# A change to a kernel

A Trainium2 kernel in raw Bass. Each change is traced through the code before it is run; then its result is given, and at the end why.

## The inputs

From the reference program:

~~~python
D_MODEL = 1024
BATCH = 1
SEQ = 512
DEPTH = 2
N_MIXERS = 2
EPS = 1e-6
LRU_WIDTH = 1280
LRU_BLOCKS = 10
LRU_BLOCK_W = LRU_WIDTH // LRU_BLOCKS
LRU_CONV = 4
LRU_C = 8.0
N_HEADS = 16
HEAD_DIM = 64
N_KV = 4
GROUP = N_HEADS // N_KV
N_BRANCH = 3
CMP_BLOCK = 32
CMP_STRIDE = 16
CMP_HIDDEN = 256
SEL_BLOCK = 64
N_SELECT = 8
WINDOW = 512
Q_BLOCK = 64
FORCED_BONUS = 1e4
NEG = -1e30
Q_COLS = N_HEADS * HEAD_DIM
KV_COLS = 2 * N_KV * HEAD_DIM
NSA_IN = Q_COLS + N_BRANCH * KV_COLS + N_BRANCH * N_HEADS
D_FF = 3072
FFN_CONV = 3
GRID_W = 64
Q_BLOCK_2 = 128
N_BRANCHES = 4
BRANCH_WIDTH = 256
A_Q_HEADS = 4
A_KV_HEADS = 2
A_HEAD_DIM = 64
ROPE_THETA = 10000.0
SSM_HEADS = 4
SSM_HEAD_DIM = 64
SSM_GROUPS = 2
SSM_STATE = 128
SSM_CONV = 5
SSM_CHUNK = 128
DIFF_HEADS = 4
DIFF_QK_DIM = 32
DIFF_V_DIM = 64
REL_BUCKETS = 32
REL_MAX_DIST = 128
SGU_GROUPS = 4
SGU_GROUP_DIM = 64
SGU_CHUNK = 128
N_EXPERTS = 16
EC_CAPACITY = 2
D_FF_EXPERT = 1024
PLE_DIM = 256
IN_WIDTH = sum(IN_SIZES)
def setup_inputs(seed=0):
    out = dict(first_inputs(seed))
    for name, value in second_inputs(seed + 1).items():
        if name != "x":
            out[name + "_2"] = value
    return out
def setup_inputs(seed=0):
    import zlib
    import numpy as np
    out = dict(_drawn_inputs(seed))
    spreads = {}
    factors = {'nsa_cmp_b1': 4.101,
     'g_qnorm_2': 8.0,
     'g_knorm_2': 8.0,
     'conv_b_2': 2.722,
     'd_skip_2': 4.017,
     'lambda_q2_2': 3.868,
     'lambda_k2_2': 5.006,
     'g_sgu_2': 2.762,
     'b_spatial_2': 2.82,
     'g_ple_2': 4.461}
    for name, (base, spread) in spreads.items():
        noise = np.random.default_rng([zlib.crc32(name.encode()), seed]).standard_normal(out[name].shape)
        drawn = base * np.exp(spread * noise) if base else spread * noise
        out[name] = __import__('jax').numpy.asarray(drawn.astype(out[name].dtype))
    for name, factor in factors.items():
        out[name] = (out[name] * factor).astype(out[name].dtype)
    return out
~~~

## The kernel

This version passes the check below. Parts that the changes do not touch are left out, as marked.

~~~python
from contextlib import ExitStack, contextmanager
import numpy as np
import concourse.bass as bass
from concourse import mybir
F32 = mybir.dt.float32
U32 = mybir.dt.uint32
F32R = mybir.dt.float32r
ALU = mybir.AluOpType
ACT = mybir.ActivationFunctionType
X = mybir.AxisListType.X
P = 128
TOK = 512
TT = TOK // P
D = 1024
# ... lines 15 to 18 left out
LRU_N = LRU_W // P
# ... lines 20 to 22 left out
FF_N = FF // P
FF_K = 3
HEADS, KV, GROUP, HD = 16, 4, 4, 64
CMP, STRIDE, CMP_HID = 32, 16, 256
N_CMP = (TOK - CMP) // STRIDE + 1
SC_W = 32
LAYERS = 2
BW = 256
NB = 4
SSM_H, SSM_K = 4, 5
DIFF_D = 32
BUCKETS = 32
# ... lines 35 to 41 left out
SPAN = TOK + 3 * P
def param_columns():
# ... lines 44 to 51 left out
    at, out = 0, {}
    for name, n in widths:
        out[name] = (at, n)
        at += n
    return out, at
def const_tables():
    p = np.arange(P)[:, None]
    eye = np.eye(P)
    tables = {
        "ident": eye,
        "flip": eye[::-1],
# ... lines 63 to 69 stand in the diff
    tables["dist"] = np.where(tables["dist"] > 0, NEG, tables["dist"])
    t = (P * np.arange(TT)[None, :, None] + p[:, :, None])
# ... lines 72 to 78 stand in the diff
    tables["rows8"] = np.stack([np.tile((p == r), (1, P)) for r in range(8)], 1).reshape(P, -1)
    tok = np.arange(TOK)
    d = np.arange(P) % 64
    freq = np.float32(10000.0) ** (-np.arange(0, 32, 2, dtype=np.float32) / np.float32(32))
    pos = np.where((d < 32)[:, None], (tok // 64)[None, :], (tok % 64)[None, :]).astype(np.float32)
    ang = pos * freq[d % 16][:, None]
    tables["cos"], tables["sin"] = np.cos(ang), np.sin(ang)
    turn = np.zeros((P, P))
    for m in range(P):
        turn[m + 16 if m % 32 < 16 else m - 16, m] = -1.0 if m % 32 < 16 else 1.0
    tables["turn"] = turn
    at, cols, parts = 0, {}, []
    for name, a in tables.items():
        a = np.asarray(a, np.float32)
        cols[name] = (at, a.shape[1])
        parts.append(a)
        at += a.shape[1]
    return cols, np.ascontiguousarray(np.concatenate(parts, 1))
def bucket_table():
    rel = np.arange(-(TOK - 1), TOK)
    half, exact = BUCKETS // 2, BUCKETS // 4
    r = np.abs(rel)
    large = exact + (np.log(np.maximum(r, 1).astype(np.float32) / exact) / np.float32(np.log(128 / exact))
                     * (half - exact)).astype(np.int32)
# ... lines 103 to 108 left out
        self.source, self.first, self.slots, self.width = source, first, slots, width
        self.units = source.shape[0]
        self.before = None
class Steps:
    def __init__(self, eng, sem):
        self.eng, self.sem, self.n, self.trip = eng, sem, 0, None
    def count(self, ins):
        self.n += 1
        ins.then_inc(self.sem, 1)
    def wait(self):
        self.eng.wait_ge(self.sem, self.n if self.trip is None else self.trip + self.n)
    def __call__(self, ins):
        self.count(ins)
        self.wait()
    @contextmanager
    def loop(self, start, end, per):
        with self.eng.Fori(start, end) as i:
            before = self.n
            self.trip = (i - start) * per
            yield i
            assert self.n == before + per, (self.n, before, per)
        self.trip = None
        self.n = before + per * (end - start)
def build(nc, io):
    pcol, n_par = param_columns()
    ccol, const = const_tables()
# ... lines 135 to 137 left out
    def sbuf(name, shape, dt=F32, parts=False):
# ... lines 139 to 141 left out
        return whole.enter_context(nc.sbuf_tensor(name, shape, dt))
    XT = sbuf("XT", [P, KD, TOK])
    HT = sbuf("HT", [P, KD, TOK], parts=True)
    RING = sbuf("RING", [P, 8, SLOT_W], parts=True)
    AR = sbuf("AR", [P, 24 * TOK], parts=True)
    WK = sbuf("WK", [P, 20 * TOK], parts=True)
    PAR = sbuf("PAR", [P, n_par])
    CST = sbuf("CST", [P, n_const])
    SM = sbuf("SM", [P, 512])
    PS = whole.enter_context(nc.psum_tensor("PS", [P, 8, TOK], F32))
    def par(name, i=0, n=1):
        at, _ = pcol[name]
        return PAR[:, bass.ds(at + i, n)]
    def cst(name, a=0, n=None):
        at, w = ccol[name]
        n = w - a if n is None else n
        return CST[:, at + a:at + a + n]
    def ar(chunk, n=1):
        return AR[:, chunk * TOK:(chunk + n) * TOK]
    def wk(chunk, n=1):
        return WK[:, chunk * TOK:(chunk + n) * TOK]
    def arc(chunk):
        return AR[:, bass.ds(chunk * TOK, TOK)]
    def bank(b, a=0, n=TOK):
        return PS[:, b, a:a + n]
# ... lines 167 to 171 left out
    def stage(names):
# ... lines 173 to 181 left out
                def _(pool):
                    for x in old:
                        pool.sem_clear(x)
# ... lines 185 to 191 left out
        w.before = [fills[w.first + j] for j in range(w.slots)]
# ... lines 193 to 203 left out
    NORM = " squared summed mean deviation inverse normed"
    SPLIT = " x_high x_low w_high w_split"
# ... lines 206 to 219 left out
    def norm_dve(dve, s, gain, at=0, out=HT, highs=None, lows=None):
# ... lines 221 to 235 left out
        return bass.AP(tensor=rounded[ap.tensor.name], offset=ap.offset, ap=ap.ap)
# ... lines 237 to 261 left out
    def in_unit(w, j, b, high, xs, k0=0, ready=None):
        for k, (x_high, x_low) in enumerate(xs):
            if ready:
                ready(k)
            at = slice((k0 + k) * P, (k0 + k + 1) * P)
            mm = three(bank(b), high[j % 2][:, at], slot(w, j)[:, at], x_high, x_low, k == 0, k == len(xs) - 1)
        return mm
    def out_stage(w, src, following):
# ... lines 270 to 272 left out
        with stage("used highs lows banked added") as (block, s):
            @block.sync
            def _(sp):
                if following:
                    following(sp)
                stream(sp, w, s["used"])
# ... lines 279 to 288 left out
            def _(pe):
                def unit(i, j, u):
                    first, final = isinstance(i, int) and u == 0, isinstance(i, int) and u == w.units - 1
                    pe.wait_ge(s["lows"], 2 * u + 2)
                    for m in range(KD):
                        at = slice(m * P, (m + 1) * P)
# ... lines 295 to 301 left out
            def _(act):
                def unit(i, j, u):
                    arrived(act, w, j, i)
                    if not isinstance(i, int) or u >= 2:
                        act.wait_ge(s["used"], u - 1)
                    high_part(XH[j % 2], src(u)).then_inc(s["highs"], 1)
                    high_part(WH[j % 2], slot(w, j)).then_inc(s["highs"], 1)
                unit_loop(act, unit)
# ... lines 310 to 325 left out
        def _(sp):
            sp.dma_start(XT[:, :, :], io["xT"].rearrange("p (k t) -> p k t", k=KD)).then_inc(s["x"], 16)
            sp.dma_start(PAR[:, :], io["params"]).then_inc(s["par"], 16)
            sp.dma_start(CST[:, :], io["const"]).then_inc(s["const"], 16)
            prefetch(sp, lru_in)
            sp.wait_ge(s["x"], 16)
            sp.wait_ge(s["par"], 16)
            sp.wait_ge(s["const"], 16)
# ... lines 334 to 343 left out
        step(v.scalar_tensor_tensor(out=out, in0=out, scalar=2.0, in1=tmp, op0=ALU.mult, op1=ALU.mult))
# ... lines 345 to 350 left out
    with stage("used multiplied gates x_copied conv root2 gated y_free g_free dve_step" + NORM
               + SPLIT + " e_ready decays r_i s_a y_gelu root padded z_ready") as (block, s):
        @block.sync
        def _(sp):
            prefetch(sp, lru_out)
            stream(sp, lru_in, s["used"])
# ... lines 357 to 384 left out
        def _(pool):
            split_weights(pool, s, lru_in, WH, s["multiplied"], D)
        @block.scalar
        def _(act):
# ... lines 389 to 396 left out
            def copy(n, j):
                act.wait_ge(s["multiplied"], 2 * n + 1)
                if not isinstance(n, int) or n >= 2:
                    act.wait_ge(s["conv"], n - 1)
                nc.scalar.activation(XB[j][:, LRU_K - 1:], bank(j), ACT.Copy).then_inc(s["x_copied"], 1)
# ... lines 402 to 427 left out
        def _(dve):
            v = nc.vector
            step = Steps(dve, s["dve_step"])
# ... lines 431 to 441 left out
            def conv(n, j):
# ... lines 443 to 445 left out
                for k in range(1, LRU_K):
                    ins = v.scalar_tensor_tensor(out=XC[j], in0=XB[j][:, k:k + TOK], scalar=cw(k), in1=XC[j],
# ... lines 448 to 474 left out
    def ffn(l, following):
# ... lines 476 to 480 left out
        with stage("used a_copied conv gelu gated b_free dve_step padded" + NORM + SPLIT) as (block, s):
            @block.sync
            def _(sp):
                prefetch(sp, ff_out[l])
                stream(sp, w, s["used"])
# ... lines 486 to 498 left out
            def _(pool):
                split_weights(pool, s, w, WH, s["used"])
            @block.scalar
            def _(act):
# ... lines 503 to 505 left out
                with act.Fori(0, FF_N // 2) as i:
                    for j in range(2):
# ... lines 508 to 511 left out
                        nc.scalar.activation(CV[j], CV[j], ACT.Gelu_apprx_tanh,
                                             bias=par("ffn_cb", l * FF_N + n)).then_inc(s["gelu"], 1)
# ... lines 514 to 517 left out
                step = Steps(dve, s["dve_step"])
# ... lines 519 to 539 left out
    ATT = " scored maxed exped weighed turned copied summed_v dve_step q_ready o_copied"
    MAXED, TURNED, COPIED, SUMMED = 2, 3, 1, 2
    SB = [wk(2 * b, 2).rearrange("p (m n) -> p m n", m=2) for b in range(3)]
    PT = [wk(6 + 2 * b, 2).rearrange("p (m n) -> p m n", m=2) for b in range(2)]
    NM, RS, RC, CO = ([SM[:, at + 2 * b:at + 2 * b + 2] for b in range(3)]
                      for at in (480, 488, 496, 504))
    class Item:
        def __init__(self, scores, width, shift, weigh, values, outs, first, final):
            self.scores, self.width, self.shift, self.weigh = scores, width, shift, weigh
            self.values, self.outs, self.first, self.final = values, outs, first, final
            self.rows = min(width, P)
    def att_pe(pe, s, items, before):
        def score(n):
            pe.wait_ge(s["maxed"], before + n + 1)
            for m, (q, k) in enumerate(items[n].scores):
                mm = nc.tensor.matmul(bank(2 * (n % 2) + m, 0, items[n].width), q, k, start=True, stop=True)
            mm.then_inc(s["scored"], 1)
        def turn(n):
# ... lines 558 to 566 left out
        def values(n):
            x = items[n]
            pe.wait_ge(s["copied"], before + n + 1 + COPIED)
            blocks = len(x.values[0])
            for kb in range(blocks):
                for m, out in enumerate(x.outs):
                    mm = nc.tensor.matmul(out, x.values[m][kb], PT[n % 2][0:x.rows, m, kb * P:kb * P + P],
                                          start=x.first and kb == 0, stop=x.final and kb == blocks - 1)
            mm.then_inc(s["summed_v"], 1)
# ... lines 576 to 584 left out
    def att_act(act, s, items, before):
        def exps(n):
            act.wait_ge(s["maxed"], before + n + 1 + MAXED)
            for m in range(2):
                buf = SB[n % 3][:, m, 0:items[n].width]
                nc.scalar.activation(buf, buf, ACT.Exp, bias=NM[n % 3][:, m:m + 1],
                                     accum_out=RS[n % 3][:, m:m + 1]).then_inc(s["exped"], 1)
        def copy(n):
            x = items[n]
            act.wait_ge(s["turned"], before + n + 1 + TURNED)
            act.wait_ge(s["summed_v"], before + n + 1)
            maps, w = len(x.values), len(x.values[0]) * P
            nc.scalar.activation(PT[n % 2][0:x.rows, 0:maps, 0:w], PS[0:x.rows, 6:6 + maps, 0:w],
                                 ACT.Copy).then_inc(s["copied"], 1)
        exps(0)
        for n in range(len(items)):
            if n + 1 < len(items):
                exps(n + 1)
            copy(n)
    def att_dve(dve, s, step, items, before):
        def shift(n):
            x = items[n]
            dve.wait_ge(s["scored"], before + n + 1)
            dve.wait_ge(s["turned"], before + n + 1)
            for ins in x.shift(SB[n % 3][:, :, 0:x.width], PS[:, 2 * (n % 2):2 * (n % 2) + 2, 0:x.width]):
                step.count(ins)
            step.wait()
            nc.vector.tensor_reduce(NM[n % 3], SB[n % 3][:, :, 0:x.width], X, ALU.max, negate=True).then_inc(s["maxed"], 1)
        shift(0)
        for n in range(len(items)):
            if n + 1 < len(items):
                shift(n + 1)
            dve.wait_ge(s["exped"], 2 * (before + n + 1))
            step(nc.vector.reciprocal(RC[n % 3], RS[n % 3]))
            for ins in items[n].weigh(step, SB[n % 3][:, :, 0:items[n].width], RC[n % 3], CO[n % 3]):
                ins.then_inc(s["weighed"], 1)
    nsa_v = Weights(io["nsa_v"], 4, 4, D)
    nsa_w1 = Weights(io["nsa_w1"], 0, 4, D)
    nsa_out = Weights(io["nsa_out"], 4, 2, D)
    VT = ar(16, 4).rearrange("p (t c) -> p t c", t=TT)
    GT = SM[:, 0:TT * 48].rearrange("p (t c) -> p t c", t=TT)
    WG = wk(10)[:, 0:KD * 48]
# ... lines 627 to 633 stand in the diff
            sp.dma_start(WG, io["nsa_gate"]).then_inc(s["g_w"], 16)
            sp.dma_start(W2, io["nsa_w2"]).then_inc(s["w2"], 16)
            stream(sp, nsa_in, s["in_proj"])
            sp.wait_ge(s["w2"], 16)
        @block.tensor
        def _(pe):
            norm_pe(pe, s)
            with pe.Fori(0, 4) as i:
                for j in range(4):
                    n = i * 4 + j
                    pe.wait_ge(s["w_split"], n + 1)
                    pe.wait_ge(s["free"], n + 1)
                    in_unit(nsa_in, j, j, WH, list(zip(XH, XL)), 0,
                            None if j else lambda k: pe.wait_ge(s["x_low"], k + 1)).then_inc(s["in_proj"], 1)
            for u in range(4):
                arrived(pe, nsa_v, u)
                for t in range(TT):
                    for k in range(KD):
                        mm = nc.tensor.matmul(bank(4 + u, t * P, P), HT[:, k, t * P:(t + 1) * P],
                                              slot(nsa_v, u)[:, k * P:(k + 1) * P], start=(k == 0), stop=(k == KD - 1))
                mm.then_inc(s["v_in"], 1)
            pe.wait_ge(s["g_w"], 16)
            pe.wait_ge(s["free"], 17)
            for t in range(TT):
                for k in range(KD):
                    mm = nc.tensor.matmul(bank(0, t * 48, 48), HT[:, k, t * P:(t + 1) * P], WG[:, k * 48:(k + 1) * 48],
                                          start=(k == 0), stop=(k == KD - 1))
            mm.then_inc(s["gate_in"], 1)
        @block.gpsimd
        def _(pool):
            split_weights(pool, s, nsa_in, WH, s["in_proj"])
        @block.scalar
        def _(act):
# ... lines 667 to 673 stand in the diff
                        act.wait_ge(s["in_proj"], n + 1)
                        nc.scalar.activation(arc(n), bank(j), ACT.Copy, scale=scale).then_inc(s["free"], 1)
            act.wait_ge(s["gate_in"], 1)
            nc.scalar.activation(GT, bank(0, 0, TT * 48).rearrange("p (t c) -> p t c", t=TT),
                                 ACT.Sigmoid).then_inc(s["gates"], 1)
        @block.vector
        def _(dve):
            norm_dve(dve, s, "nsa_g", highs=XH, lows=XL)
            for u in range(4):
# ... lines 683 to 694 stand in the diff
            prefetch(sp, nsa_w1)
            prefetch(sp, nsa_out)
            stream(sp, nsa_w1, s["used"])
        @block.vector
        def _(dve):
            for v in range(2):
                for h in range(2):
                    for q in range(2):
                        rows = slice(64 * q, 64 * q + 64)
                        for a in range(2):
                            for odd in range(2):
                                src = ar(8 + 2 * v + h)[rows].rearrange("p (c l o) -> p o l c", l=STRIDE // 2, o=2)
                                at, _ = pcol["cmp_pos"]
                                first = at + v * CMP + a * STRIDE
                                pos = PAR[rows, first + odd:first + STRIDE:2].unsqueeze(2).to_broadcast([64, STRIDE // 2, N_CMP])
                                nc.vector.tensor_tensor(BLK[64 * odd:64 * odd + 64, v, a * 8:a * 8 + 8, q, h, :],
                                                        src[:, odd, :, a:a + N_CMP], pos, ALU.add).then_inc(s["blocks"], 1)
            nc.vector.memset(HID, 0.0).then_inc(s["padded"], 1)
            dve.wait_ge(s["k_in"], 1)
            for q in range(2):
                nc.vector.tensor_copy(KC[64 * q:64 * q + 64],
# ... lines 716 to 722 stand in the diff
                pe.wait_ge(s["blocks"], 16 * v + 16)
                for u in range(4):
                    arrived(pe, nsa_w1, u, v)
                    for l4 in range(4):
                        l = 4 * u + l4
                        mm = nc.tensor.matmul(bank(v, 0, CMP_HID)[0:ROWS], BLK[:, v, l].rearrange("p q h c -> p (q h c)"),
                                              slot(nsa_w1, u)[:, l4 * CMP_HID:(l4 + 1) * CMP_HID],
                                              start=(l == 0), stop=(l == CMP // 2 - 1))
                    mm.then_inc(s["used"], 1)
            for v in range(2):
                pe.wait_ge(s["hidden"], v + 1)
                for h in range(2):
                    mm = nc.tensor.transpose(bank(4 + 2 * v + h, 0, ROWS), HBLK[v][:, h * P:(h + 1) * P],
                                             cst("ident")[0:ROWS, 0:ROWS])
                mm.then_inc(s["turned"], 1)
            pe.wait_ge(s["act_in"], 4)
            for q in range(2):
                for h in range(2):
                    mm = nc.tensor.matmul(bank(q, 0, 2 * SC_W), W2[:, h * P:(h + 1) * P],
# ... lines 742 to 750 stand in the diff
            act.wait_ge(s["padded"], 1)
            for v in range(2):
                act.wait_ge(s["used"], 4 * (v + 1))
                nc.scalar.activation(HBLK[v], bank(v, 0, CMP_HID)[0:ROWS], ACT.Copy).then_inc(s["hidden"], 1)
            for v in range(2):
                act.wait_ge(s["turned"], v + 1)
                for h in range(2):
# ... lines 758 to 828 stand in the diff
    ffn(1, lambda sp: prefetch(sp, mix_in[0]))
    mix_v = [Weights(io["mix_v"][l], 4, 3, D) for l in range(LAYERS)]
    branch = [Weights(io["branch"][l], 0, 4, SLOT_W) for l in range(LAYERS)]
    mix_out = [Weights(io["mix_out"][l], 4, 2, D) for l in range(LAYERS)]
    ple_w = [Weights(io["ple"][l], 4, 4, SLOT_W) for l in range(LAYERS)]
    rows_dram = nc.dram_tensor("bias_rows", (4, 2 * TOK), F32, kind="Internal").ap()
    bias_dram = nc.dram_tensor("bias_tables", (P, 7 * TOK), F32, kind="Internal").ap()
    AQ, AK, CQ, CK, SZ, SX, SBm, SCm, DU = 0, 2, 3, 5, 7, 9, 11, 13, 15
    VM = ar(17, 5).rearrange("p (t c) -> p t c", t=TT)
    CV_, DV = P, 3 * P
    DT = ar(22)[0:8]
    BR = 12
    WDT = SM[:, 384:384 + KD * 8]
    def head_norm_pe(pe, s, n, b):
        pe.wait_ge(s["hn_squared"], n + 1)
        nc.tensor.matmul(bank(b), cst("ones64"), wk(10), start=True, stop=True).then_inc(s["hn_summed"], 1)
    def head_norm_act(act, s, n, src):
        nc.scalar.activation(wk(10), src, ACT.Square).then_inc(s["hn_squared"], 1)
        act.wait_ge(s["hn_mean"], n + 1)
        nc.scalar.activation(wk(11), wk(11), ACT.Sqrt).then_inc(s["hn_root"], 1)
    def head_norm_dve(dve, s, step, n, b, out, src, gain):
        dve.wait_ge(s["hn_summed"], n + 1)
        nc.vector.tensor_scalar(wk(11), bank(b), 1.0 / 64, EPS, ALU.mult, ALU.add).then_inc(s["hn_mean"], 1)
        dve.wait_ge(s["hn_root"], n + 1)
        step(nc.vector.reciprocal(wk(11), wk(11)))
        step(nc.vector.scalar_tensor_tensor(out=out, in0=src, scalar=gain, in1=wk(11), op0=ALU.mult, op1=ALU.mult))
    HEAD_NORM = " hn_squared hn_summed hn_mean hn_root"
    def mix_project(l):
# ... lines 857 to 859 left out
        with stage("used_v in_proj free dt_w rest_in v_in v_out dt_out" + NORM + SPLIT) as (block, s):
            @block.sync
            def _(sp):
                prefetch(sp, wv)
                sp.dma_start(WDT, io["mix_dt"][l]).then_inc(s["dt_w"], 16)
                stream(sp, w, s["in_proj"])
                stream(sp, wv, s["used_v"])
            @block.tensor
            def _(pe):
                norm_pe(pe, s)
                with pe.Fori(0, 4) as i:
                    for j in range(4):
                        n = i * 4 + j
                        pe.wait_ge(s["w_split"], n + 1)
                        pe.wait_ge(s["free"], n + 1)
                        in_unit(w, j, j, WH, list(zip(XH, XL)), 0,
                                None if j else lambda k: pe.wait_ge(s["x_low"], k + 1)).then_inc(s["in_proj"], 1)
                pe.wait_ge(s["free"], 20)
# ... lines 878 to 900 left out
            def _(pool):
                split_weights(pool, s, w, WH, s["in_proj"])
            @block.scalar
            def _(act):
                act.sem_inc(s["free"], 4)
# ... lines 906 to 917 left out
            def _(dve):
                norm_dve(dve, s, "mix_g", l * KD, highs=XH, lows=XL)
                for u in range(5):
                    dve.wait_ge(s["v_in"], u + 1)
                    nc.vector.tensor_copy(VM[:, :, u * P:(u + 1) * P],
                                          bank((4, 5, 6, 7, 1)[u]).rearrange("p (t c) -> p t c", t=TT)).then_inc(s["v_out"], 1)
    def grouped(l):
        chunks = [AQ, AQ + 1, AK]
        with stage("turned_in rotated_in o_out att_ready" + ATT + HEAD_NORM) as (block, s):
            items = []
            for c in range(2):
                for t in range(TT):
                    def shift(dst, src):
                        return [nc.vector.tensor_copy(dst, src)]
                    def weigh(step, p, rc, co):
                        return [nc.vector.tensor_scalar(p[:, m], p[:, m], rc[:, m:m + 1], None, ALU.mult)
                                for m in range(2)]
                    halves = [slice(0, 64), slice(64, 128)]
# ... lines 936 to 940 left out
            def _(sp):
                prefetch(sp, branch[l])
# ... lines 943 to 947 left out
                    nc.tensor.matmul(bank(3 + n), cst("turn"), ar(chunks[n]), start=True, stop=True).then_inc(s["rotated_in"], 1)
                pe.wait_ge(s["att_ready"], 3)
                pe.sem_inc(s["turned"], TURNED)
                pe.sem_inc(s["summed_v"], SUMMED)
# ... lines 952 to 954 left out
                act.sem_inc(s["copied"], COPIED)
# ... lines 956 to 965 left out
                step = Steps(dve, s["dve_step"])
# ... lines 967 to 978 left out
                dve.sem_inc(s["maxed"], MAXED)
# ... lines 980 to 983 left out
    def ssm_prepare(l):
        CB = [WK[:, 9 * TOK + b * (TOK + 4):9 * TOK + (b + 1) * (TOK + 4)] for b in range(2)]
        AC = SM[0:8, 100:104]
        with stage("padded copied_in conv silu act_step a_ready e_ready sums steps_t x_t out_t dve_step") as (block, s):
# ... lines 988 to 1001 left out
            def _(dve):
                v = nc.vector
                step = Steps(dve, s["dve_step"])
# ... lines 1005 to 1017 left out
                v.tensor_tensor_scan(FS, ones, DA, 0.0, ALU.mult, ALU.add).then_inc(s["sums"], 1)
                v.tensor_tensor_scan(BS[:, ::-1], ones, DA[:, ::-1], 0.0, ALU.mult, ALU.add).then_inc(s["sums"], 1)
                for n in range(6):
# ... lines 1021 to 1023 left out
                    for k in range(1, SSM_K):
                        ins = v.scalar_tensor_tensor(out=ar(SX + n), in0=CB[n % 2][:, k:k + TOK], scalar=cw(k),
# ... lines 1026 to 1042 left out
                        mm = nc.tensor.transpose(bank(0, (w * TT + t) * 8, 8), rows[:, t * P:(t + 1) * P], cst("ident")[0:8, 0:8])
# ... lines 1044 to 1047 left out
                        mm = nc.tensor.transpose(bank(1 + c, t * P, P), ar(SX + c)[:, t * P:(t + 1) * P], cst("ident"))
                mm.then_inc(s["x_t"], 1)
    def ssm_scan(l):
        n_of = lambda h, sb: h * TT + sb
        exps = lambda n: sum(4 - (m % TT in (0, TT - 1)) for m in range(n + 1))
# ... lines 1053 to 1057 left out
        with stage("rows_in rows_out g_in masked exped weighted y_in gated gate_z dve_step squared summed mean root normed free_e"
# ... lines 1059 to 1088 left out
            def _(act):
                for h in range(SSM_H):
# ... lines 1091 to 1094 left out
                    for sb in range(TT):
# ... lines 1096 to 1104 left out
                        if sb:
                            nc.scalar.activation(EX[b][:, 0:sb * P], RW[h % 2][1][:, 0:sb * P], ACT.Exp,
                                                 bias=bwd).then_inc(s["exped"], 1)
# ... lines 1108 to 1117 left out
                step = Steps(dve, s["dve_step"])
# ... lines 1119 to 1129 left out
                    dve.wait_ge(s["exped"], exps(n))
# ... lines 1131 to 1147 left out
                dve.wait_ge(s["exped"], exps(SSM_H * TT - 1))
# ... lines 1149 to 1154 left out
    BIAS = ar(7, 7).rearrange("p (h m) -> p h m", h=4)
# ... lines 1156 to 1181 left out
            def _(dve):
                dve.wait_ge(s["rows"], 1)
                nc.vector.tensor_copy(wk(2, 2)[0:4], PS[0:4, 0:2].rearrange("p b n -> p (b n)")).then_inc(s["copied"], 1)
                for n in range(8):
                    dve.wait_ge(s["flipped"], n + 1)
                    nc.vector.tensor_copy(wk(4, 7)[:, n * HALF:(n + 1) * HALF], bank(n, 0, HALF)).then_inc(s["out_copied"], 1)
# ... lines 1188 to 1196 left out
                        def shift(dst, src, bias=bias):
                            return [nc.vector.scalar_tensor_tensor(out=dst, in0=src, scalar=DIFF_D ** -0.5, in1=bias,
                                                                   op0=ALU.mult, op1=ALU.add)]
                        def weigh(step, p, rc, co):
                            step(nc.vector.tensor_tensor(co[:, 1:2], rc[:, 1:2], LAM[:, 3:4], ALU.mult))
                            step(nc.vector.tensor_scalar(p[:, 1], p[:, 1], co[:, 1:2], None, ALU.mult))
                            return [nc.vector.scalar_tensor_tensor(out=p[:, 0], in0=p[:, 0], scalar=rc[:, 0:1], in1=p[:, 1],
                                                                   op0=ALU.mult, op1=ALU.subtract)]
# ... lines 1205 to 1210 left out
            def _(sp):
                sp.dma_start(ar(7, 7), bias_dram).then_inc(s["bias"], 16)
# ... lines 1213 to 1216 left out
                pe.sem_inc(s["turned"], TURNED)
                pe.sem_inc(s["summed_v"], SUMMED)
# ... lines 1219 to 1226 left out
                act.sem_inc(s["copied"], COPIED)
# ... lines 1228 to 1236 left out
                step = Steps(dve, s["dve_step"])
# ... lines 1238 to 1244 left out
                dve.sem_inc(s["maxed"], MAXED)
# ... lines 1246 to 1253 left out
            def _(sp):
                sp.dma_start(WS, io["spatial"][l]).then_inc(s["ws"], 16)
                sp.dma_start(BSP, io["spatial_b"][l]).then_inc(s["bs"], 16)
# ... lines 1257 to 1300 left out
        X = [HT[:, k] for k in range(KD)] + [wk(BR + k) for k in range(2 * NB)]
# ... lines 1302 to 1304 left out
            def _(sp):
                prefetch(sp, mix_out[l])
                stream(sp, w, s["gates_in"])
# ... lines 1308 to 1319 left out
            def _(pool):
                split_weights(pool, s, w, WH, s["gates_in"])
# ... lines 1322 to 1334 left out
                dve.sem_inc(s["free"], NB)
# ... lines 1336 to 1338 left out
                step = Steps(dve, s["dve_step"])
# ... lines 1340 to 1343 left out
                        v.tensor_tensor(PR[j], SG[j], bank(4 + j), ALU.mult).then_inc(s["free"], 1)
# ... lines 1345 to 1350 left out
    def route(l, pw):
# ... lines 1352 to 1354 left out
        MX, SU = SM[:, 320:324], SM[:, 324:328]
        AT = wk(18)[0:EXPERTS]
        VALS, IDF = wk(19)[0:EXPERTS, 0:CAP], wk(19)[0:EXPERTS, CAP:2 * CAP]
        IDX = wk(19)[0:EXPERTS, 2 * CAP:3 * CAP].bitcast(U32)
        with stage("w_in logits act_exp aff_t tok_t tok_out aff_ready picked sel_in sel_out rows_in hots dve_step" + NORM) as (block, s):
            @block.sync
            def _(sp):
                sp.dma_start(WR, io["router"][l]).then_inc(s["w_in"], 16)
                for j in range(MOE_R):
                    sp.dma_start(ar(4 * j, 4), io["moe"][l, j]).then_inc(moe_filled[j], 16)
                prefetch(sp, ple_w[l])
                sp.wait_ge(s["w_in"], 16)
# ... lines 1367 to 1382 left out
                            mm = nc.tensor.transpose(bank(2 + n % 4, k * P, P), HT[:, 4 * half + k, t * P:(t + 1) * P], cst("ident"))
# ... lines 1384 to 1386 left out
                    mm = nc.tensor.transpose(bank(1, t * P, P)[0:EXPERTS], AF3[:, t], cst("ident"))
# ... lines 1388 to 1395 left out
                    mm = nc.tensor.matmul(bank(e // 8, (e % 8) * CAP, CAP), cst("ident")[0:EXPERTS, e:e + 1].to_broadcast([EXPERTS, P]),
                                          IDF, start=True, stop=True)
# ... lines 1398 to 1411 left out
                step = Steps(dve, s["dve_step"])
# ... lines 1413 to 1439 left out
        before = 16 * UN // MOE_R * PAIRS * l
        XE = HT[:, 0:2].rearrange("p a t -> p (a t)").rearrange("p (k c) -> p k c", k=KD)
        HID = HT[:, 2:4]
# ... lines 1443 to 1553 left out
            def _(sp):
                sp.dma_start(PE_, io["pT"][l]).then_inc(s["p_in"], 16)
                if following:
                    following(sp)
                stream(sp, w, s["gates_in"])
# ... lines 1559 to 1571 left out
            def _(pool):
                split_weights(pool, s, w, WH, s["gates_in"])
# ... lines 1574 to 1589 left out
                dve.sem_inc(s["free"], 4)
# ... lines 1591 to 1598 left out
                        v.tensor_tensor(PR[j], SG[j], bank(4 + j), ALU.mult).then_inc(s["free"], 1)
# ... lines 1600 to 1604 left out
        def _(pe):
            norm_pe(pe, s)
        @block.scalar
        def _(act):
            norm_act(act, s)
        @block.vector
        def _(dve):
            norm_dve(dve, s, "final1_g", 0, XT)
# ... lines 1613 to 1627 left out
        def _(pe):
            norm_pe(pe, s)
        @block.scalar
        def _(act):
            norm_act(act, s)
        @block.vector
        def _(dve):
            norm_dve(dve, s, "final_g")
        @block.sync
        def _(sp):
            sp.wait_ge(s["normed"], KD)
            sp.dma_start(io["out"].rearrange("p (k t) -> p k t", k=KD), HT[:, :, :]).then_inc(s["stored"], 16)
            sp.wait_ge(s["stored"], 16)
# ... lines 1641 to 1653 left out
    gate = a["lru_gate_w"][0].transpose(1, 2, 0, 3).reshape(LRU_N, P, 2 * P)
# ... lines 1655 to 1664 left out
    def put(name, value, rows=P):
        at, w = cols[name]
# ... lines 1667 to 1686 left out
    w2 = a["nsa_cmp_w2"][0].reshape(2, 2, P, HD)
# ... lines 1688 to 1694 left out
    two = range(LAYERS)
# ... lines 1696 to 1710 left out
        gate = in_units(a["w_branch_gate_2"][l]).reshape(NB, KD, P, D)
# ... lines 1712 to 1724 left out
    for at, name in enumerate(("w_exp_gate_2", "w_exp_up_2", "w_exp_down_2")):
# ... lines 1726 to 1766 left out
~~~

## The check

Each version is built for the chip and then run in the instruction-level simulator with its race detector on. The run must end, and the outputs must be finite and agree with the reference within bounds. A version can fail by a data race, a semaphore race, a deadlock, NaN or inf, wrong values, a read of memory that it has not written, or a refusal by the build. The simulator fills memory that was never written with NaN and refuses most reads of bytes that still belong to an earlier tile. The race detector takes semaphore waits and drains, with what follows from them, as order. Queue order serves between TensorE's matmuls and transposes, except in the row-tile case below; on another engine it does not order a compute instruction's write after an earlier compute instruction's read, whatever the distance. It also counts as data races, when nothing orders them, two engines on one PSUM bank and 32-partition quadrant, reads included; two matmuls from different row tiles of one tiling mode into one bank and quadrant; and two Pool instructions in which different Q7 cores both read or both write the same 16 partitions, the cores being counted from each operand's start partition. A wait on an engine's compute instruction covers its earlier compute instructions. Most reads of SBUF or PSUM bytes last written under another tensor's name are refused, padding included.

## Change 1, to the kernel above

~~~diff
--- before.py
+++ after.py
@@ -63,7 +63,7 @@
         "ones": np.ones((P, P)),
         "ones64": (p // 64 == np.arange(P)[None, :] // 64).astype(float),
         "dist": np.arange(SPAN)[None, :] - 3 * P - p,
-        "slope": np.tile(2.0 ** (-8.0 * np.arange(1, HEADS + 1) / HEADS), (P, 1)),
+        "slope": np.tile(-2.0 ** (-8.0 * np.arange(1, HEADS + 1) / HEADS), (P, 1)),
         "tok": np.tile(np.arange(TOK, dtype=float), (P, 1)),
         "tok_p": np.arange(P)[:, None] + P * np.arange(TT)[None, :],
     }
@@ -72,7 +72,7 @@
     c = np.arange(SC_W)[None, None, :]
     seen = (c * STRIDE + CMP - 1 <= t) & (c < N_CMP)
     tables["cdist"] = np.where(seen, -(t - (c * STRIDE + (CMP - 1) / 2)), NEG).reshape(P, -1)
-    tables["cseen"] = seen.astype(float).reshape(P, -1)
+    tables["cany"] = seen.any(2).astype(float)
     q = np.arange(P)[None, :]
     tables["after"] = np.where(p > q, NEG, 0.0)
     tables["before"] = np.where(p < q, NEG, 0.0)
@@ -627,7 +627,7 @@
     W2 = wk(11)
     WH = [ar(20, 2), ar(22, 2)]
     XH, XL = [wk(k) for k in range(KD)], [wk(12 + k) for k in range(KD)]
-    with stage("in_proj free v_in g_w w2 gate_in v_out gates" + NORM + SPLIT) as (block, s):
+    with stage("in_proj free v_in g_w w2 gate_in v_out gates gates_seen" + NORM + SPLIT) as (block, s):
         @block.sync
         def _(sp):
             prefetch(sp, nsa_v)
@@ -667,7 +667,7 @@
             act.sem_inc(s["free"], 4)
             norm_act(act, s)
             split_act(act, s, XH)
-            for half, scale in ((0, HD ** -0.5), (1, 1.0)):
+            for half, scale in ((0, -HD ** -0.5), (1, 1.0)):
                 with act.Fori(2 * half, 2 * half + 2) as i:
                     for j in range(4):
                         n = i * 4 + j
@@ -683,12 +683,16 @@
                 dve.wait_ge(s["v_in"], u + 1)
                 nc.vector.tensor_copy(VT[:, :, u * P:(u + 1) * P],
                                       bank(4 + u).rearrange("p (t c) -> p t c", t=TT)).then_inc(s["v_out"], 1)
+            dve.wait_ge(s["gates"], 1)
+            nc.vector.tensor_tensor(GT[:, :, 0:HEADS], GT[:, :, 0:HEADS],
+                                    cst("cany").unsqueeze(2).to_broadcast([P, TT, HEADS]), ALU.mult
+                                    ).then_inc(s["gates_seen"], 1)
     ROWS = KV * N_CMP
     BLK = wk(0, 8)[:, 0:CMP * ROWS].rearrange("p (v l q h c) -> p v l q h c", v=2, l=CMP // 2, q=2, h=2)
     HBLK = [wk(12 + v)[0:ROWS, 0:CMP_HID] for v in range(2)]
     HID = wk(8, 1).rearrange("p (v h q g c) -> p v h q g c", v=2, h=2, q=2, g=2)
     KC = SM[:, 192:192 + 2 * SC_W].rearrange("p (h c) -> p h c", h=2)
-    VC = wk(19)[0:SC_W, 0:KV * HD]
+    VC = wk(19)[:, 0:KV * HD]
     with stage("used blocks hidden turned act_in padded k_in v_in k_out v_out") as (block, s):
         @block.sync
         def _(sp):
@@ -716,7 +720,7 @@
                                       bank(q, 0, 2 * SC_W)[64 * q:64 * q + 64].rearrange("p (h c) -> p h c", h=2)
                                       ).then_inc(s["k_out"], 1)
             dve.wait_ge(s["v_in"], 1)
-            nc.vector.tensor_copy(VC, bank(2, 0, KV * HD)[0:SC_W]).then_inc(s["v_out"], 1)
+            nc.vector.tensor_copy(VC, bank(2, 0, KV * HD)).then_inc(s["v_out"], 1)
         @block.tensor
         def _(pe):
             for v in range(2):
@@ -742,9 +746,10 @@
                                           HID[:, 0, h, q].rearrange("p g c -> p (g c)"), start=(h == 0), stop=(h == 1))
             mm.then_inc(s["k_in"], 1)
             for g in range(KV):
-                for h in range(2):
-                    mm = nc.tensor.matmul(bank(2, g * HD, HD)[0:SC_W], HID[:, 1, h, g % 2, g // 2],
-                                          W2[:, (2 + h) * P:(2 + h) * P + HD], start=(h == 0), stop=(h == 1))
+                for t in range(TT):
+                    for h in range(2):
+                        mm = nc.tensor.matmul(bank(2, g * HD, HD)[SC_W * t:SC_W * (t + 1)], HID[:, 1, h, g % 2, g // 2],
+                                              W2[:, (2 + h) * P:(2 + h) * P + HD], start=(h == 0), stop=(h == 1))
             mm.then_inc(s["v_in"], 1)
         @block.scalar
         def _(act):
@@ -758,71 +763,172 @@
                     nc.scalar.activation(HID[:, v, h].rearrange("p q g c -> p (q g) c")[:, :, 0:N_CMP],
                                          bank(4 + 2 * v + h, 0, ROWS).rearrange("p (g c) -> p g c", g=KV),
                                          ACT.Gelu_apprx_tanh, bias=par("cmp_b1", 2 * v + h)).then_inc(s["act_in"], 1)
-    QS = wk(10)
-    with stage(ATT[1:]) as (block, s):
-        def items_of(pair, r):
-            out = []
-            halves = [slice(0, 64), slice(64, 128)]
-            groups = (2 * pair, 2 * pair + 1)
-            slopes = [CST[:, bass.ds(ccol["slope"][0] + r + g * GROUP, 1)] for g in groups]
-            for t in range(TT):
-                for br in range(3):
-                    w = SC_W if br == 0 else P * (t + 1)
-                    dist = cst("cdist", t * SC_W, w) if br == 0 else cst("dist", 3 * P - P * t, w)
-                    gates = SM[:, 0:TT * 48].rearrange("p (x r) -> p x r", r=GROUP)[:, 12 * t + 4 * br + 2 * pair:
-                                                                                   12 * t + 4 * br + 2 * pair + 2,
-                                                                                   bass.ds(r, 1)]
-                    def shift(dst, src, dist=dist):
-                        return [nc.vector.scalar_tensor_tensor(out=dst[:, m], in0=dist, scalar=slopes[m], in1=src[:, m],
-                                                               op0=ALU.mult, op1=ALU.add) for m in range(2)]
-                    def weigh(step, p, rc, co, t=t, br=br, w=w, gates=gates):
-                        step(nc.vector.tensor_tensor(co, rc, gates.rearrange("p x r -> p (x r)"), ALU.mult))
-                        if br == 0:
-                            return [nc.vector.scalar_tensor_tensor(out=p[:, m], in0=p[:, m], scalar=co[:, m:m + 1],
-                                                                   in1=cst("cseen", t * SC_W, w), op0=ALU.mult,
-                                                                   op1=ALU.mult) for m in range(2)]
-                        return [nc.vector.tensor_scalar(p[:, m], p[:, m], co[:, m:m + 1], None, ALU.mult)
-                                for m in range(2)]
-                    scores, values = [], []
-                    for rows, g in zip(halves, groups):
-                        scores.append((QS[rows, t * P:(t + 1) * P],
-                                       KC[rows, pair] if br == 0 else ar(10 + 2 * br + pair)[rows, 0:w]))
-                        values.append([VC[:, g * HD:(g + 1) * HD]] if br == 0 else
-                                      [VT[:, kb, (br - 1) * 256 + g * HD:(br - 1) * 256 + (g + 1) * HD]
-                                       for kb in range(t + 1)])
-                    out.append(Item(scores, w, shift, weigh, values, [bank(4, t * P, P)[rows] for rows in halves],
-                                    br == 0, br == 2))
-            return out
-        ITEMS = TT * 3
+    CHUNKS, STEP = HEADS // 2, 2 * TT + 1
+    ITEMS = CHUNKS * STEP
+    BT = [[WK[:, 10 * TOK + (2 * b + m) * SPAN:10 * TOK + (2 * b + m + 1) * SPAN] for m in range(2)] for b in range(2)]
+    NMC, RSC, RCC, COC = ([SM[:, 256 + 8 * n:264 + 8 * n].rearrange("p (m t) -> p m t", m=2)] for n in range(4))
+    NMC, RSC, RCC, COC = NMC[0], RSC[0], RCC[0], COC[0]
+    with stage("scored maxed exped weighed turned copied summed_v biased o_copied dve_step") as (block, s):
+        halves = [slice(0, 64), slice(64, 128)]
+        def place(n):
+            c, k = divmod(n, STEP)
+            return c, k == 0, (k - 1) // 2, 1 + (k - 1) % 2
+        def counted(n):
+            return 2 * (n + 1) - (n + STEP) // STEP if n >= 0 else 0
+        @block.gpsimd
+        def _(pool):
+            for c in range(CHUNKS):
+                if c >= 2:
+                    pool.wait_ge(s["maxed"], counted((c - 1) * STEP - 1))
+                for m in range(2):
+                    head = GROUP * (2 * (c // GROUP) + m) + c % GROUP
+                    nc.gpsimd.tensor_scalar(BT[c % 2][m], cst("dist"), cst("slope", head, 1), None,
+                                            ALU.mult).then_inc(s["biased"], 1)
         @block.tensor
         def _(pe):
-            pe.sem_inc(s["turned"], TURNED)
-            pe.sem_inc(s["summed_v"], SUMMED)
-            for pair in range(2):
-                with pe.Fori(0, GROUP) as r:
-                    chunk = r + pair * GROUP
-                    pe.wait_ge(s["q_ready"], chunk + 1)
-                    pe.wait_ge(s["o_copied"], chunk)
-                    att_pe(pe, s, items_of(pair, r), chunk * ITEMS)
+            def score(n):
+                c, compressed, t, br = place(n)
+                pair = c // GROUP
+                if n >= 2:
+                    pe.wait_ge(s["maxed"], counted(n - 2))
+                if compressed:
+                    for t in range(TT):
+                        for m, rows in enumerate(halves):
+                            mm = nc.tensor.matmul(bank(2 * (n % 2) + m, t * SC_W, SC_W), ar(c)[rows, t * P:(t + 1) * P],
+                                                  KC[rows, pair], start=True, stop=True)
+                else:
+                    w = P * (t + 1)
+                    for m, rows in enumerate(halves):
+                        mm = nc.tensor.matmul(bank(2 * (n % 2) + m, 0, w), ar(c)[rows, t * P:(t + 1) * P],
+                                              ar(10 + 2 * br + pair)[rows, 0:w], start=True, stop=True)
+                mm.then_inc(s["scored"], 1)
+            def turn(n):
+                c, compressed, t, br = place(n)
+                pe.wait_ge(s["weighed"], counted(n))
+                if n:
+                    pe.wait_ge(s["copied"], n)
+                for m in range(2):
+                    if compressed:
+                        mm = nc.tensor.transpose(bank(6, m * P, P), SB[n % 3][:, m, 0:P], cst("ident"))
+                    else:
+                        for kb in range(t + 1):
+                            mm = nc.tensor.transpose(bank(6 + m, kb * P, P), SB[n % 3][:, m, kb * P:(kb + 1) * P], cst("ident"))
+                mm.then_inc(s["turned"], 1)
+            def values(n):
+                c, compressed, t, br = place(n)
+                pair = c // GROUP
+                pe.wait_ge(s["copied"], n + 1)
+                if compressed:
+                    if c >= 2:
+                        pe.wait_ge(s["o_copied"], c - 1)
+                    for t in range(TT):
+                        at = slice(t * SC_W, (t + 1) * SC_W)
+                        for m, rows in enumerate(halves):
+                            g = 2 * pair + m
+                            mm = nc.tensor.matmul(bank(4 + c % 2, t * P, P)[rows], VC[at, g * HD:(g + 1) * HD],
+                                                  PT[n % 2][at, 0, m * P:(m + 1) * P], start=(t == 0), stop=False,
+                                                  skip_group_check=True)
+                else:
+                    for kb in range(t + 1):
+                        for m, rows in enumerate(halves):
+                            g = 2 * pair + m
+                            mm = nc.tensor.matmul(bank(4 + c % 2, t * P, P)[rows],
+                                                  VT[:, kb, (br - 1) * 256 + g * HD:(br - 1) * 256 + (g + 1) * HD],
+                                                  PT[n % 2][:, m, kb * P:(kb + 1) * P], start=False,
+                                                  stop=(br == 2 and kb == t), skip_group_check=True)
+                mm.then_inc(s["summed_v"], 1)
+            score(0)
+            score(1)
+            for n in range(ITEMS):
+                if n + 2 < ITEMS:
+                    score(n + 2)
+                turn(n)
+                if n:
+                    values(n - 1)
+            values(ITEMS - 1)
         @block.scalar
         def _(act):
-            act.sem_inc(s["copied"], COPIED)
-            for pair in range(2):
-                with act.Fori(0, GROUP) as r:
-                    chunk = r + pair * GROUP
-                    act.wait_ge(s["o_copied"], chunk)
-                    nc.scalar.activation(QS, arc(chunk), ACT.Copy).then_inc(s["q_ready"], 1)
-                    att_act(act, s, items_of(pair, r), chunk * ITEMS)
-                    act.wait_ge(s["summed_v"], chunk * ITEMS + ITEMS + SUMMED)
-                    nc.scalar.activation(HT[:, bass.ds(chunk, 1)].rearrange("p a t -> p (a t)"), bank(4),
-                                         ACT.Copy).then_inc(s["o_copied"], 1)
+            def exps(n):
+                c, compressed, t, br = place(n)
+                act.wait_ge(s["maxed"], counted(n))
+                if compressed:
+                    buf = SB[n % 3][:, :, 0:P]
+                    nc.scalar.activation(buf, buf, ACT.Exp, scale=-1.0).then_inc(s["exped"], 1)
+                    return
+                for m in range(2):
+                    buf = SB[n % 3][:, m, 0:P * (t + 1)]
+                    nc.scalar.activation(buf, buf, ACT.Exp, bias=NM[n % 3][:, m:m + 1], scale=-1.0,
+                                         accum_out=RS[n % 3][:, m:m + 1]).then_inc(s["exped"], 1)
+            def copy(n):
+                c, compressed, t, br = place(n)
+                act.wait_ge(s["turned"], n + 1)
+                if n >= 2:
+                    act.wait_ge(s["summed_v"], n - 1)
+                if compressed:
+                    nc.scalar.activation(PT[n % 2][:, 0, 0:2 * P], bank(6, 0, 2 * P), ACT.Copy).then_inc(s["copied"], 1)
+                else:
+                    w = P * (t + 1)
+                    nc.scalar.activation(PT[n % 2][:, :, 0:w], PS[:, 6:8, 0:w], ACT.Copy).then_inc(s["copied"], 1)
+            def output(c):
+                act.wait_ge(s["summed_v"], STEP * (c + 1))
+                nc.scalar.activation(HT[:, c], bank(4 + c % 2), ACT.Copy).then_inc(s["o_copied"], 1)
+            exps(0)
+            for n in range(ITEMS):
+                if n + 1 < ITEMS:
+                    exps(n + 1)
+                copy(n)
+                if n >= STEP and n % STEP == 1:
+                    output(n // STEP - 1)
+            output(CHUNKS - 1)
         @block.vector
         def _(dve):
-            dve.sem_inc(s["maxed"], MAXED)
+            v = nc.vector
             step = Steps(dve, s["dve_step"])
-            for pair in range(2):
-                with step.loop(0, GROUP, ITEMS * 4) as r:
-                    att_dve(dve, s, step, items_of(pair, r), (r + pair * GROUP) * ITEMS)
+            def shift(n):
+                c, compressed, t, br = place(n)
+                dve.wait_ge(s["scored"], n + 1)
+                if n >= 3:
+                    dve.wait_ge(s["turned"], n - 2)
+                if compressed:
+                    for m in range(2):
+                        head = GROUP * (2 * (c // GROUP) + m) + c % GROUP
+                        step.count(v.scalar_tensor_tensor(out=SB[n % 3][:, m, 0:P], in0=cst("cdist"), scalar=cst("slope", head, 1),
+                                                          in1=bank(2 * (n % 2) + m, 0, P), op0=ALU.mult, op1=ALU.add))
+                    step.wait()
+                    x = SB[n % 3][:, :, 0:P].rearrange("p m (t c) -> p m t c", t=TT)
+                    step(v.tensor_reduce(NMC, x, X, ALU.min))
+                    v.tensor_tensor(x, x, NMC.unsqueeze(3).to_broadcast([P, 2, TT, SC_W]), ALU.subtract).then_inc(s["maxed"], 1)
+                    return
+                if t == 0 and br == 1:
+                    dve.wait_ge(s["biased"], 2 * (c + 1))
+                w = P * (t + 1)
+                for m in range(2):
+                    v.tensor_tensor_reduce(SB[n % 3][:, m, 0:w], bank(2 * (n % 2) + m, 0, w),
+                                           BT[c % 2][m][:, 3 * P - P * t:3 * P - P * t + w], 1.0, 3e38, ALU.add, ALU.min,
+                                           NM[n % 3][:, m:m + 1]).then_inc(s["maxed"], 1)
+            def weigh(n):
+                c, compressed, t, br = place(n)
+                dve.wait_ge(s["exped"], counted(n))
+                if compressed:
+                    first = 2 * GROUP * (c // GROUP) + c % GROUP
+                    gates = GT.rearrange("p t c -> p c t")[:, first:first + GROUP + 1:GROUP, :]
+                    x = SB[n % 3][:, :, 0:P].rearrange("p m (t c) -> p m t c", t=TT)
+                    step(v.tensor_reduce(RSC, x, X, ALU.add))
+                    step(v.reciprocal(RCC, RSC))
+                    step(v.tensor_tensor(COC, RCC, gates, ALU.mult))
+                    v.tensor_tensor(x, x, COC.unsqueeze(3).to_broadcast([P, 2, TT, SC_W]), ALU.mult).then_inc(s["weighed"], 1)
+                    return
+                step(v.reciprocal(RC[n % 3], RS[n % 3]))
+                for m in range(2):
+                    gate = HEADS * br + GROUP * (2 * (c // GROUP) + m) + c % GROUP
+                    p = SB[n % 3][:, m, 0:P * (t + 1)]
+                    v.tensor_scalar(p, p, RC[n % 3][:, m:m + 1], GT[:, t, gate:gate + 1], ALU.mult, ALU.mult
+                                    ).then_inc(s["weighed"], 1)
+            shift(0)
+            for n in range(ITEMS):
+                if n + 1 < ITEMS:
+                    shift(n + 1)
+                weigh(n)
     out_stage(nsa_out, lambda k: HT[:, bass.ds(k, 1)].rearrange("p a t -> p (a t)") if not isinstance(k, int) else HT[:, k],
               lambda sp: prefetch(sp, ff_in[1]))
     mix_in = [Weights(io["mix_in"][l], 0, 4, D) for l in range(LAYERS)]
~~~

### Trace

1. The hunks, in order.
 - `slope` becomes negative; `cseen` (P x 128) becomes `cany` (P x 4).
 - The projection stage gains `gates_seen`. The Q scale becomes `-HD ** -0.5`, and a DVE multiply of GT columns 0 to 15 by `cany` is added.
 - `VC` grows from 32 to 128 partitions of wk(19), and its copy from bank 2 is widened to match.
 - The value projection writes bank 2 four times, at partitions 32t.
 - The attention stage is rewritten as 8 chunks of 9 items: one compressed item, then 2 branches x 4 blocks. Pool fills BT; score banks are 0 to 3, output banks 4 and 5, turn banks 6 and 7. The semaphores are `scored maxed exped weighed turned copied summed_v biased o_copied dve_step`.

2. Signs. With Q negated, the score is -(q·k). The `dist` entries are at most 0 or NEG, and the negative slope makes them positive. The row minimum and `scale=-1.0` then give exp(min - x), with NM holding the minimum as `bias`. Is a wholly unseen compressed row harmful? Its entries are all about 1e30 times the slope magnitude, so subtraction leaves equal finite values and a finite sum. `cany` zeroes its gate. No NaN arises here.

3. The GT multiply. `dve.wait_ge(s["gates"], 1)` follows the one Sigmoid that writes GT. Shapes are [P, 4, 16], with `cany` [P, 4] broadcast over 16. Both operands are in SBUF, so it is legal on VectorE.

4. The widened VC. For each g and t, two K=128 matmuls write 32 partitions by 64 columns at bank 2. All contract over 128 partitions, so t changes only the column tile (0, 32, 64, 96), not the row tile. `start=(h == 0)` clears the bank's bits in that one quadrant; the other g columns there are finished groups or are started later. g=3, t=3, h=1 carries the `v_in` increment, which covers the whole set. The copy therefore reads 128 written partitions.

5. Memory of the new stage. SPAN is 512 + 384 = 896, so BT covers 4 x 896 = 3584 columns, chunks 10 to 16 of WK. SB has chunks 0 to 5, PT 6 to 9, VC 19. NMC, RSC, RCC and COC take SM 256 to 287; GT ends at 192 and KC at 256. Nothing overlaps.

6. The counts. `counted(n)` is 2(n+1) - (n+9)//9: n=0 gives 1, n=1 gives 3, n=8 gives 17, n=9 gives 18. The compressed item increments `maxed`, `exped` and `weighed` once and the others twice, so these agree. For n=71 the value is 144 - 8 = 136 = 8 x 17.

7. Pool and BT. At c=2 Pool waits for `counted(8)` = 17, which is all of chunk 0's reads of BT[0]. DVE waits `biased` 2(c+1) at each chunk's first ordinary item. Does the second Pool instruction conflict with the first? They write different BT[m] bytes and only read `dist` and `slope` in common, and every operand starts at partition 0, so the same Q7 core serves the same 16 partitions in both. Closed. Pool touches SBUF alone.

8. SB, NM, RS, RC. `shift(n)` waits `turned` n-2, so item n-3 is transposed out of SB[n%3]. That transposition waited on `weighed`, which orders the new RC write after the old reads. NM is safe because `weigh(n-3)` waited for its Exp. The RS write by ScalarE waits `maxed` of item n, which DVE issues after the stepped reciprocal of n-3.

9. PSUM between engines. `score(n)` waits for `maxed` of n-2 on the same bank pair. `turn(n)` waits `copied` n before banks 6 and 7 are rewritten. PT[n%2] is rewritten after `summed_v` n-1, thus after values(n-2). Bank 4 + c%2 is reused after `o_copied` c-1: at c=2 that is output 0. These waits hold.

10. Row tiles in scores. The halves use K=64 at partitions 0 and 64, but m also selects the bank `2 * (n % 2) + m`. Each bank sees one row tile. No conflict between them.

11. Row tiles in the compressed values. The lines are `VC[at, g * HD:(g + 1) * HD]` and `PT[n % 2][at, 0, m * P:(m + 1) * P]` with `at = slice(t * SC_W, (t + 1) * SC_W)`. At c=0:
 - t=0: K=32 at partitions 0 to 31, row tile 0, out bank 4 columns 0 to 127, partitions 0 to 63 for m=0 and 64 to 127 for m=1.
 - t=1: partitions 32 to 63, row tile 32, bank 4 columns 128 to 255, same partitions.
 - t=2 and t=3: row tiles 64 and 96, same bank and quadrants.

 All eight have K=32 and M=64, one tiling mode. Does anything order t=0, m=0 against t=1, m=0? The loop contains no wait; the only increment is on the last matmul, and `pe.wait_ge(s["copied"], n + 1)` stands before the loop. Queue order does not serve here: the Trainium skill's PSUM page states that different row tiles may not access one bank at the same time and that software must synchronise them. Disjoint columns do not help, since its collision unit is bank x quadrant. The removed version used `VC[0:SC_W]` only, a single row tile, so this exposure is new.

12. The flags at the same place. `start=(t == 0)` clears bits over bank 4 and the written quadrants, and t=1 to 3 then overwrite where bits are clear, provided they run in order. The values intended are right. The later K=128 matmuls accumulate and are not of the same tiling mode. Only the ordering of step 11 is unmet.

13. Operand legality. Start partitions 0, 32, 64 and 96 are allowed row positions by the TensorE page, and both operands of each matmul share the slice. `tensor_tensor_reduce` takes one PSUM input and one SBUF input. No refusal is visible.

14. Weighing. The counts, buffers and signs hold. The compressed value matmuls put four row tiles into one bank and quadrant with no wait between them, in every chunk and on every schedule, starting with item 0. The forecast is a data race on PSUM bank 4 between TensorE matmuls.

Verdict before the run: it fails with a data race (chance of passing: 6 in 100).

### Result

The version failed with a data race.

~~~text
PsumBankConflict: PSUM bank conflict (core 0): PE WRITE(PS) and the earlier PE WRITE(PS) both use PSUM bank 4, partitions 0-31, and nothing orders them: the earlier instruction is PE instruction #3127 and engine PE is only synchronized with PE instructions through #3122. PSUM collision: two Tensor Engine matmuls from different row tiles (stationary operands at SBUF partitions 0 and 32, tiling mode 32x64) write the same PSUM bank quadrant (partitions 0-63 and 0-63) without ordering. The PE array runs different row tiles of one tiling mode concurrently; on trn2 this is NRT error 1004 (PSUM_COLLISION) at 4 or more fp32 columns per matmul and silently wrong sums at 1-2 columns.
Prior Instruction I-3449 :  PE Matmult wait:S[st8_copied]>=1 out=[dt.float32@PS_set+2048:[[4096, 64], [1, 128]]] in=[dt.float32@WK_set+3072:[[10240, 32], [1, 128]], dt.float32@WK_set+9728:[[10240, 32], [1, 64]]] start_tensor_calc=True stop_tensor_calc=False tile_size=(32, 64) tile_position=(0, 0) 
Current Instruction I-3451 :  PE Matmult out=[dt.float32@PS_set+2176:[[4096, 64], [1, 128]]] in=[dt.float32@WK_set+330752:[[10240, 32], [1, 128]], dt.float32@WK_set+337408:[[10240, 32], [1, 64]]] start_tensor_calc=False stop_tensor_calc=False tile_size=(32, 64) tile_position=(32, 0) 
~~~

## Trying a fix

Step 11 found this fault. I-3449 is t=0 and I-3451 is t=1, both m=0, at stationary partitions 0 and 32, mode 32x64, PSUM bank 4. A repair can order each row tile after its predecessor; a completion wait between values of `t` keeps the four-block packing.

~~~diff
--- before.py
+++ after.py
@@ -769,5 +769,5 @@
     NMC, RSC, RCC, COC = ([SM[:, 256 + 8 * n:264 + 8 * n].rearrange("p (m t) -> p m t", m=2)] for n in range(4))
     NMC, RSC, RCC, COC = NMC[0], RSC[0], RCC[0], COC[0]
-    with stage("scored maxed exped weighed turned copied summed_v biased o_copied dve_step") as (block, s):
+    with stage("scored maxed exped weighed turned copied summed_v biased o_copied dve_step row_done") as (block, s):
         halves = [slice(0, 64), slice(64, 128)]
         def place(n):
@@ -824,4 +824,6 @@
                     for t in range(TT):
                         at = slice(t * SC_W, (t + 1) * SC_W)
+                        if t:
+                            pe.wait_ge(s["row_done"], (TT - 1) * c + t)
                         for m, rows in enumerate(halves):
                             g = 2 * pair + m
@@ -829,4 +831,6 @@
                                                   PT[n % 2][at, 0, m * P:(m + 1) * P], start=(t == 0), stop=False,
                                                   skip_group_check=True)
+                        if t + 1 < TT:
+                            mm.then_inc(s["row_done"], 1)
                 else:
                     for kb in range(t + 1):
~~~

Each chunk adds three `row_done` increments, and t=1 to 3 wait for 3c+t, so every row tile starts after the m=1 matmul before it, which covers m=0. The waits refer only to matmuls already issued, so they cannot deadlock. The later K=128 matmuls use another tiling mode and rely on queue order. The remaining risk is a fault hidden behind the first stop, although the other counts, buffers and signs recount correctly. Chance of passing: 85 in 100.

The patched version passed the check.

The run confirms that the waits order the four row tiles and that no second fault that the check can find was hidden; the patched version was not run on a chip. The patch cures the fault. It gives up the overlap between matmuls of different `t`. For the same m the shared bank and quadrants forbid that overlap. The wait also holds m=0 of one `t` behind m=1 of the `t` before it, which writes other quadrants, so that part of the order is more than the check's rule asks. Within one `t`, m=0 and m=1 have no wait between them. No other printed place needs mending: the score halves stand in separate banks.

## Why change 1 failed

The deciding rule is in the check's text and the PSUM page of the Trainium skill: queue order does not serve across row tiles of one tiling mode in one bank and quadrant. Before the change `VC` was `wk(19)[0:SC_W, 0:KV * HD]`, so each compressed value matmul used row tile 0 and queue order was enough. A chip would be harmed: that page measured error 1004 at 4 or more fp32 columns, and these write 128 (not run there).

The trace in hindsight. Step 11 decided it: it found four row tiles sharing a bank and its quadrants, with the sole wait ahead of the loop. Recounted and right: 3584 columns of `BT` in chunks 10 to 16, `counted` giving 1, 3, 17, 18 and 136, and SM 256 to 287.

The patched version keeps the negated signs, the `cany` gate, the counts and the score row tiles split by bank, so the doubts closed in steps 2, 6 and 10 are settled for the check. So is step 12: the K=128 matmuls that follow in the same bank needed no wait of their own.

Step 11 leaned on no left-out line. The 1e30 of step 2 rests on the kernel's `NEG`, whose line is left out, though the reference program prints -1e30.

To carry over. When a change makes matmuls start their contraction rows at different partitions, check whether different row tiles of one tiling mode reach the same PSUM bank and quadrant with nothing but queue order between them; disjoint columns do not separate them.
